# A change to a kernel

A Trainium2 kernel in raw Bass. Each change is traced through the code before it is run; then its result is given, and at the end why.

## The inputs

From the reference program:

~~~python
D_MODEL = 1024
BATCH = 1
SEQ = 1024
DEPTH = 1
D_ATT = D_MODEL // 2
D_SSM = D_MODEL - D_ATT
HEAD_DIM = 64
ATT_HEADS = D_ATT // HEAD_DIM
ATT_KV_HEADS = 2
GQA = ATT_HEADS // ATT_KV_HEADS
KV_DIM = ATT_KV_HEADS * HEAD_DIM
L_CMP = 32
CMP_STRIDE = 16
L_SLC = 64
TOP_N = 8
WIN = 256
QBLK = 128
FORCE_SCORE = 1.0e4
NEG_INF = -1.0e30
SSM_HEAD_DIM = 64
SSM_HEADS = D_SSM // SSM_HEAD_DIM
SSM_GROUPS = 2
HEADS_PER_GROUP = SSM_HEADS // SSM_GROUPS
D_STATE = 128
CONV_W = 4
SSD_CHUNK = 128
D_CONV = D_SSM + 2 * SSM_GROUPS * D_STATE
N_EGROUPS = 4
EXPERTS_PER_GROUP = 4
N_EXPERTS = N_EGROUPS * EXPERTS_PER_GROUP
TOP_K_INNER = 2
D_EXPERT = 256
SPLIT_SIZES = (D_ATT, KV_DIM, KV_DIM, KV_DIM, KV_DIM, KV_DIM, KV_DIM, ATT_HEADS * 3, D_SSM, D_CONV, SSM_HEADS)
D_IN = sum(SPLIT_SIZES)
EPS = 1e-6
kernel_name = "nsa_ssd_hymba_hiermoe_trunk"
~~~

The reference program's inputs, by name, type and shape:

~~~text
x: float32 [1, 1024, 1024]
attn_norm_w: float32 [1, 1024]
w_in: float32 [1, 1024, 2848]
q_norm_w: float32 [1, 64]
k_norm_w: float32 [1, 3, 64]
cmp_pe: float32 [1, 2, 32, 64]
cmp_w1: float32 [1, 2, 2048, 64]
cmp_w2: float32 [1, 2, 64, 64]
attn_out_norm_w: float32 [1, 512]
conv_w: float32 [1, 4, 1024]
conv_b: float32 [1, 1024]
dt_bias: float32 [1, 8]
A_log: float32 [1, 8]
D_skip: float32 [1, 8]
ssm_norm_w: float32 [1, 512]
w_out: float32 [1, 1024, 1024]
ffn_norm_w: float32 [1, 1024]
router_g_w: float32 [1, 1024, 4]
router_g_b: float32 [1, 4]
router_e_w: float32 [1, 1024, 16]
router_e_b: float32 [1, 16]
w_gate: float32 [1, 16, 1024, 256]
w_up: float32 [1, 16, 1024, 256]
w_down: float32 [1, 16, 256, 1024]
~~~

## The kernel

This version passes the check below. Parts that the changes do not touch are left out, as marked.

~~~python
from collections import namedtuple
from contextlib import ExitStack
import concourse.bass as bass
from concourse import mybir
F32 = mybir.dt.float32
BF16 = mybir.dt.bfloat16
I32 = mybir.dt.int32
ACT = mybir.ActivationFunctionType
ALU = mybir.AluOpType
AX = mybir.AxisListType
P = 128
D = 1024
S = 1024
NT = S // P
KD = D // P
HD = 64
NH = 8
NG = 2
GQ = NH // NG
BANK = 512
# ... lines 21 to 28 left out
SH = 8
EPS = 1e-6
NEG = -1.0e30
CMP_COLS = 64
# ... lines 33 to 53 left out
Z_HEAD = 4
def shape_constants():
# ... lines 56 to 75 left out
    rows = np.zeros((NG, CMP_COLS, HD + 17), np.float32)
# ... lines 77 to 82 left out
    rows = np.stack([valid & ~forced, np.where(forced, 1.0e4, np.where(valid, 0.0, -1.0))]).astype(np.float32)
# ... lines 84 to 94 left out
class Names:
    def __init__(self, nc, stack):
        self.nc, self.stack = nc, stack
    def sb(self, name, shape, dt=F32):
        return self.stack.enter_context(self.nc.sbuf_tensor(name, shape, dt))
    def ps(self, name, shape, dt=F32):
        return self.stack.enter_context(self.nc.psum_tensor(name, shape, dt))
    def sem(self, name):
        return self.stack.enter_context(self.nc.semaphore(name))
class Order:
    def __init__(self, engine, sem):
        self.engine, self.sem, self.n = engine, sem, 0
    def mark(self, ins):
        self.n += 1
        ins.then_inc(self.sem, 1)
    def wait(self):
        self.engine.wait_ge(self.sem, self.n)
    def done(self, ins):
        self.mark(ins)
        self.wait()
def build(nc, A, C, out, last="merge"):
    stack = ExitStack()
    with stack:
        N = Names(nc, stack)
        M = {}
# ... lines 120 to 125 left out
def setup_memory(nc, N, M, A, C):
# ... lines 127 to 137 left out
    M["head_rows"] = sb("head_rows", [P, 3, SH])
    M["tri"] = sb("tri", [P, P])
    M["gate_dt"] = sb("gate_dt", [P, NT, 32])
    M["big_u"] = sb("big_u", [P, KD * S])
# ... lines 142 to 162 left out
    M["ps"] = N.ps("ps", [P, 8, BANK])
    M["s_w_out"] = [N.sem("w_out_loaded0"), N.sem("w_out_loaded1")]
    M["dt_steps"] = N.sem("dt_steps")
    M["idx_ready"] = N.sem("slot_index")
    M["s_rows"] = [N.sem("slot_rows0"), N.sem("slot_rows1")]
    M["w_out_scaled"] = N.sem("w_out_scaled")
    M["w_out_sums"] = N.sem("w_out_sums")
    M["h_stored"] = N.sem("h_stored")
    M["s_expert"] = [N.sem(f"expert_loaded{r}") for r in range(RING)]
# ... lines 172 to 184 left out
    M["q_rows"] = N.sem("query_rows")
# ... lines 186 to 189 left out
    at = [0]
# ... lines 191 to 194 left out
        M[name] = view if dt == F32 else view.bitcast(dt)
# ... lines 196 to 228 left out
def project(nc, N, M, A, C, out):
    sem = N.sem
    x_in = M["misc"][:, 0:2048].rearrange("p (b n) -> p b n", b=2)
    xn1 = M["misc"][:, 2048:3072]
    uT = M["big_u"][:, :].rearrange("p (k t) -> p k t", k=KD)
# ... lines 234 to 244 left out
    ps, ident, vecT, qkT = M["ps"], M["ident"], M["vecT"], M["qkT"]
# ... lines 246 to 260 left out
    ord_act, ord_dve, ord_pool = sem("scalar_order1"), sem("vector_order1"), sem("pool_order1")
# ... lines 262 to 291 left out
    def w_sums(p):
        _, a12, a21, _ = w_quarters(p)
        rows = sums_odd if p % 2 else sums_even
# ... lines 295 to 302 left out
    with nc.Block() as block:
        @block.sync
        def _(sp):
# ... lines 306 to 309 left out
            def load_w(n):
# ... lines 311 to 320 left out
                for h in range(2):
                    sp.dma_start(wbuf[:, b, 4 * h:4 * h + 4, :],
                                 w_in[:, 4 * h:4 * h + 4, col:col + BANK]).then_inc(s_w[b], 16)
# ... lines 324 to 328 left out
            sp.dma_start(ident[:, :], C["ident"]).then_inc(s_const, 16)
# ... lines 330 to 344 left out
            for i, name in enumerate(("dt_bias", "A_log", "D_skip")):
                sp.dma_start(M["head_rows"][:, i, :], A[name][0].partition_broadcast(P)).then_inc(s_krows, 16)
            sp.dma_start(M["tri"][:, :], C["tri"]).then_inc(s_krows, 16)
            load_x_weights(0)
            load_w(KVB)
            sp.dma_start(M["behind_win"], C["behind_win"]).then_inc(s_tables, 16)
            sp.dma_start(M["behind"], C["behind"]).then_inc(s_tables, 16)
# ... lines 352 to 354 left out
            sp.dma_start(M["stage_mask"], C["mask_later"]).then_inc(s_stage, 16)
# ... lines 356 to 365 left out
            sp.dma_start(M["v_cmp"][:, 0:HD + 17], C["v_cmp_start"]).then_inc(s_small, 16)
            sp.dma_start(M["score_rows"], C["score_rows"].rearrange("p a b c -> p (a b c)")).then_inc(s_small, 16)
            sp.dma_start(M["before"], C["before"].partition_broadcast(P)).then_inc(s_small, 16)
            sp.dma_start(M["behind_cmp"], C["behind_cmp"].rearrange("p c n -> p (c n)")).then_inc(s_tables, 16)
# ... lines 370 to 512 left out
        def _(act):
# ... lines 514 to 552 left out
            def silu(m):
                act.wait_ge(conv_out, m + 1)
                nc.scalar.activation(conv[:, m, 3:3 + S], acc[:, m % 2, :], ACT.Silu).then_inc(conv_silu, 1)
# ... lines 556 to 573 left out
            for c in range(Z_HEAD):
# ... lines 575 to 577 left out
                if c == 1:
                    act.wait_ge(c_read, 2)
                    nc.scalar.activation(hid[:, :, 0:N_CMP], ps[:, 1, 0:NG * N_CMP].rearrange("e (g n) -> e g n", g=NG),
                                         ACT.Silu, bias=M["pe_bias"][:, 0:1]).then_inc(c_hid, 1)
# ... lines 582 to 636 left out
        def _(dve):
# ... lines 638 to 740 left out
            o.mark(nc.vector.tensor_copy(M["masksb"][:, :], M["stage_mask"]))
            o.mark(nc.vector.tensor_copy(M["identb"][:, :], ident[:, :]))
            dve.wait_ge(conv_silu, KD)
            for quarter in range(4):
                last = transpose_queries(nc, M, 0, quarter)
# ... lines 746 to 758 left out
Parts = namedtuple("Parts", "sync gpsimd tensor scalar vector")
AttReady = namedtuple("AttReady", "z_copied z_tiles rows_done")
CMP, WIN, SEL = range(3)
def attend_groups():
    groups = [(CMP, 0), (WIN, 0)]
    for c in range(NT):
        if c + 1 < NT:
            groups += [(CMP, c + 1), (WIN, c + 1)]
        groups += [(SEL, c)]
    return groups
def key_blocks(br, c):
    return {CMP: [0], WIN: list(range(max(0, c - 2), c + 1)), SEL: list(range(c + 1))}[br]
def score_slots(br, c):
    n = len(key_blocks(br, c))
# ... lines 773 to 779 stand in the diff
    keys = {WIN: M["k_win"], SEL: M["k_sel"]}
    vals = {WIN: M["v_win"], SEL: M["v_sel"]}
    behind_cmp = M["behind_cmp"].rearrange("p (c n) -> p c n", c=NT)
    key_hot = M["key_hot"]
    sel_bias = M["sel_bias"].rearrange("p (b q) -> p b q", b=2)
    uT = M["big_u"][:, :].rearrange("p (k t) -> p k t", k=KD)
    w_z = M["big_w"][:, KD * BANK:].rearrange("p (k n) -> p k n", k=KD)
# ... lines 787 to 790 left out
    by_head = lambda v: v.rearrange("p (g r d) -> p g r d", g=NG, r=GQ)
# ... lines 792 to 794 left out
    before = M["before"].rearrange("p (j i) -> p j i", j=N_BLK)
# ... lines 796 to 804 left out
    z_full, z_copied = sem("z_full"), sem("z_copied")
    rows_done = sem("attention_rows_done")
    ord_dve, ord_act = sem("vector_order2"), sem("scalar_order2")
    dt_sem, head_rows, tri, ones = M["dt_steps"], M["head_rows"], M["tri"], M["ones"]
# ... lines 809 to 812 left out
    J = len(slots)
    first_slot, last_slot = {}, {}
    for j, (gi, br, c, pairs) in enumerate(slots):
        first_slot.setdefault((br, c), j)
# ... lines 817 to 820 left out
    def columns(j):
        gi, br, c, pairs = slots[j]
        return CMP_COLS if br == CMP else len(key_blocks(br, c)) * P
    def place(j, i, g):
        n, pairs = columns(j), slots[j][3]
        if n * len(pairs) <= BANK:
            return ps[:, g, i * n:(i + 1) * n]
        if n <= BANK:
            return ps[:, 2 * i + g, 0:n]
        return ps[:, 2 * g:2 * g + 2, :].rearrange("p b n -> p (b n)")[:, 0:n]
    def weights(j, i, g):
        n = columns(j)
        at = (j % 2) * 2048 + (i * NG + g) * n
        return w_rows[:, at:at + n]
    def blocks_of(j):
        gi, br, c, pairs = slots[j]
        if br == CMP:
            return [(None, r, 0) for r in pairs]
        return [(g, r, b) for i, g, r in heads_of(j) for b in range(len(key_blocks(br, c)))]
    def banks_of(j):
# ... lines 841 to 847 stand in the diff
        copies_before.append(copies_before[-1] + len(banks_of(j)))
    sel_at = {first_slot[SEL, c] - 2: c for c in range(NT // 2, NT)}
    sel_count = {c: i + 1 for i, c in enumerate(sorted(sel_at.values()))}
    prep_at = first_slot[SEL, NT // 2]
    bank_users, copy_use, sel_use, prep_use = [], [], {}, None
    for j in range(J + 2):
        if 1 <= j <= J:
            for k in range(len(banks_of(j - 1))):
                copy_use.append(len(bank_users))
                bank_users.append((wT_done, len(copy_use)))
        if j in sel_at:
            sel_use[sel_at[j]] = len(bank_users)
            bank_users.append((sel_rows, sel_count[sel_at[j]]))
        if j == prep_at:
            prep_use = len(bank_users)
# ... lines 863 to 880 stand in the diff
        select_at[last_slot[CMP, c] + 3] = (c, (0,))
        select_at[last_slot[CMP, c] + 4] = (c, (1, 2))
    def sync(sp):
        sp.wait_ge(z_copied, NT - Z_HEAD)
        for k in range(KD // 2, KD):
            sp.dma_start(M["big_w"][:, k * D:(k + 1) * D], A["w_out"][0, k * P:(k + 1) * P, :]).then_inc(M["s_w_out"][1], 16)
    def tensor(pe):
# ... lines 888 to 891 left out
        def scores(j):
            gi, br, c, pairs = slots[j]
            if j == first_slot[br, c]:
                if br == CMP:
                    pe.wait_ge(q_rows, c + 1)
                elif br == SEL and c in sel_count:
# ... lines 898 to 908 stand in the diff
                        for g in range(NG):
                            rows = slice(g * 64, (g + 1) * 64)
                            nc.tensor.matmul(place(j, i, g)[:, at:at + w], sel_bias[rows, c % 2, :], key_hot[rows, at:at + w],
                                             start=True, stop=False)
                    for g in range(NG):
                        rows = slice(g * 64, (g + 1) * 64)
                        k0 = 0 if br == CMP else key_blocks(br, c)[0] * P + at
                        rhs = k_cmp[rows, :] if br == CMP else keys[br][rows, k0:k0 + w]
                        last = nc.tensor.matmul(place(j, i, g)[:, at:at + w], Q[rows, c % 4, r * P:(r + 1) * P], rhs,
                                                start=not chosen, stop=True)
                last.then_inc(scores_full, 1)
        def transposes(j, k):
# ... lines 921 to 924 left out
            for i in range(len(blocks)):
                at = (j % 2) * 2048 + k * BANK + i * P
                last = nc.tensor.transpose(ps[:, bank, i * P:(i + 1) * P], w_rows[:, at:at + P], ident[:, :])
            last.then_inc(wT_full, 1)
        def values(j, a, b):
            gi, br, c, pairs = slots[j]
            if a == 0:
                if j == first_slot[br, c] and gi >= 1:
# ... lines 933 to 935 left out
            w = HD + 17 if br == CMP else HD + 1
            for x in range(a, b):
                g, r, blk = blocks[x]
                if br == CMP:
                    for g in range(NG):
                        rows = slice(g * 64, (g + 1) * 64)
                        last = nc.tensor.matmul(ps[:, 6 + g, r * w:(r + 1) * w], weightsT(j, 0)[rows, x * P:(x + 1) * P],
                                                v_cmp[rows, 0:w], start=True, stop=True)
                    continue
                at = key_blocks(br, c)
                last = nc.tensor.matmul(ps[:, 6 + g, r * w:(r + 1) * w], weightsT(j, x // 4)[:, (x % 4) * P:(x % 4 + 1) * P],
                                        vals[br][:, at[blk], g, :], start=(blk == 0), stop=(blk == len(at) - 1))
# ... lines 948 to 958 left out
        def z_pieces(a, b):
            for i in range(a, b):
                c, k = Z_HEAD + i // KD, i % KD
                if k == 0 and c >= Z_HEAD + 2:
                    pe.wait_ge(z_copied, c - Z_HEAD - 1)
# ... lines 964 to 967 left out
        for j in range(J + 2):
# ... lines 969 to 973 left out
            if n_v and slots[j - 2][1] == CMP:
                values(j - 2, 0, n_v)
                v = n_v
            if j in piece_at:
                z_pieces(piece_at[j][0], piece_at[j][1])
            if j == J + 1:
                next_tensor(pe)
            for k in range(n_t):
# ... lines 982 to 985 left out
                if k == 0 and j in piece_at:
                    z_pieces(piece_at[j][1], piece_at[j][2])
                transposes(j - 1, k)
            if n_t == 0 and j in piece_at:
                z_pieces(piece_at[j][1], piece_at[j][2])
# ... lines 991 to 996 left out
    def scalar(act):
        o = Order(act, ord_act)
        nc.scalar.activation(M["sg"].rearrange("p (c n) -> p c n", c=NT), M["gate_dt"][:, :, 0:NGATE], ACT.Exp,
                             scale=-1.0).then_inc(gates_exp, 1)
        def exponentials(j):
            gi, br, c, pairs = slots[j]
            for x, (i, g, r) in enumerate(heads_of(j)):
                act.wait_ge(max_ready, heads_before[j] + x + 1)
                w, h = weights(j, i, g), g * GQ + r
# ... lines 1006 to 1013 left out
        for j in range(J + 1):
            if j >= 1:
                copy_weights(j - 1)
            if j < J:
                exponentials(j)
            for c in z_copy_at.get(j, ()):
                act.wait_ge(z_full, c - Z_HEAD + 1)
                nc.scalar.activation(z[:, c, :], ps[:, z_bank(c), :], ACT.Copy).then_inc(z_copied, 1)
            if j == last_slot[SEL, 2]:
                act.wait_ge(dt_sem, 2)
# ... lines 1024 to 1033 stand in the diff
            dve.wait_ge(gates_exp, 1)
            o.done(nc.vector.tensor_scalar(M["sg"], M["sg"], 1.0, None, ALU.add))
            o.done(nc.vector.reciprocal(M["sg"], M["sg"]))
        def queries(c, quarter):
            if quarter == 0 and c >= 4:
                dve.wait_ge(scores_full, pairs_before(last_slot[SEL, c - 4] + 1))
            last = transpose_queries(nc, M, c, quarter)
            if quarter == 3:
                last.then_inc(q_rows, 1)
        def pairs_before(j):
            return heads_before[j] // NG
        def scores_with_distance(j):
            gi, br, c, pairs = slots[j]
            n = columns(j)
            if br == CMP:
                table = behind_cmp[:, c, :]
            else:
                table = M["behind_win"][:, WIN_KEYS - n:] if br == WIN else M["behind"][:, S - n:]
            for i, g, r in heads_of(j):
                h = g * GQ + r
                if g == 0:
                    upto = len(pairs) if n * len(pairs) <= BANK else i + 1
# ... lines 1056 to 1059 left out
        def read_values(gi):
            br, c = groups[gi]
            dve.wait_ge(pv_done, last_slot[br, c] + 1)
            w = HD + 17 if br == CMP else HD + 1
            O = ps[:, 6:8, 0:GQ * w].rearrange("p g (r n) -> p g r n", r=GQ)
            dst, tmp = by_head(o_att[:, c, :]), by_head(M["o_tmp"])
            gate_at = {CMP: 0, SEL: 1, WIN: 2}[br]
            d, f = (v[:, br, :].rearrange("p (g r) -> p g r", g=NG) for v in (den, coef))
            if br == CMP:
# ... lines 1069 to 1073 left out
            fb = f.unsqueeze(3).broadcast_to([P, NG, GQ, HD])
            if br == CMP:
                if c >= NT // 2:
                    o.mark(nc.vector.tensor_tensor(imp_h.rearrange("p (g r j) -> p g r j", g=NG, r=GQ), O[:, :, :, HD + 1:w],
                                                   d.unsqueeze(3).broadcast_to([P, NG, GQ, N_BLK]), ALU.mult))
                o.done(nc.vector.tensor_tensor(dst, O[:, :, :, 0:HD], fb, ALU.mult))
                dve.sem_inc(o_read, 1)
            else:
# ... lines 1082 to 1084 left out
                if gi == len(groups) - 1:
                    dve.sem_inc(rows_done, 1)
        def select(c, step):
            all4 = [P, NG, N_BLK, N_BLK]
            sc, im = (v.rearrange("p (g j) -> p g j", g=NG) for v in (score, imp))
            si, sj = sc.unsqueeze(2).broadcast_to(all4), sc.unsqueeze(3).broadcast_to(all4)
            g3, e3 = (v.rearrange("p (g j i) -> p g j i", g=NG, j=N_BLK) for v in (gt, eq))
            row = lambda a: score_rows[:, a, c, :].unsqueeze(1).broadcast_to([P, NG, N_BLK])
            if step == 0:
                o.done(nc.vector.tensor_reduce(im, imp_h.rearrange("p (g r j) -> p g j r", g=NG, r=GQ), AX.X, ALU.add))
                o.done(nc.vector.tensor_tensor(sc, im, row(0), ALU.mult))
                o.done(nc.vector.tensor_tensor(sc, sc, row(1), ALU.add))
                o.mark(nc.vector.tensor_tensor(g3, si, sj, ALU.is_gt))
            elif step == 1:
                o.done(nc.vector.tensor_tensor(e3, si, sj, ALU.is_equal))
                o.done(nc.vector.tensor_tensor(e3, e3, before.unsqueeze(1).broadcast_to(all4), ALU.mult))
            else:
                if sel_count[c] > 1:
                    dve.wait_ge(sel_full, sel_count[c] - 1)
                o.done(nc.vector.tensor_tensor(gt, gt, eq, ALU.add))
                o.done(nc.vector.tensor_reduce(rank, gt.rearrange("p (x i) -> p x i", i=N_BLK), AX.X, ALU.add))
                nc.vector.tensor_scalar(M["sel01"].rearrange("p (g j) -> p g j", g=NG)[:, :, 0:N_BLK],
                                        rank.rearrange("p (g j) -> p g j", g=NG), float(TOP_N) - 0.5, None, ALU.is_lt)\
                    .then_inc(sel_ready, 1)
# ... lines 1109 to 1112 left out
        def ssd_constants():
            prep = Order(dve, prep_steps)
            bank = 4 + prep_use % 2
            dve.wait_ge(prep_full, 1)
            prep.mark(nc.vector.tensor_scalar(flat(2), ps[:, bank, 0:64], -1.0, None, ALU.mult))
            prep.mark(nc.vector.tensor_copy(flat(4), ps[:, bank, 0:64]))
            prep.done(nc.vector.tensor_copy(flat(5), ps[:, bank, 64:128]))
            nc.vector.tensor_tensor(flat(3), flat(5), flat(4), ALU.subtract).then_inc(dt_sem, 1)
            dve.wait_ge(dt_sem, 7)
            nc.vector.tensor_copy(flat(6)[:, 0:1], flat(3)[:, 0:1]).then_inc(dt_sem, 1)
        for j in range(J + 2):
            if j < J:
# ... lines 1125 to 1136 stand in the diff
                if (br, c) == (SEL, 1):
                    o.done(nc.vector.tensor_tensor(part(0), M["gate_dt"][:, :, NGATE:],
                                                   head_rows[:, 0, :].unsqueeze(1).broadcast_to([P, NT, SH]), ALU.add))
                    nc.vector.tensor_scalar(flat(1), flat(0), 0.0, None, ALU.max).then_inc(dt_sem, 1)
# ... lines 1141 to 1143 left out
                if (br, c) == (SEL, 3):
                    dve.wait_ge(dt_sem, 3)
                    nc.vector.tensor_tensor(flat(0), flat(0), flat(1), ALU.add).then_inc(dt_sem, 1)
                    dve.wait_ge(dt_sem, 4)
                    nc.vector.tensor_scalar(flat(6), flat(0), -1.0, None, ALU.mult).then_inc(dt_sem, 1)
# ... lines 1149 to 1154 stand in the diff
                ssd_constants()
    return Parts(sync, None, tensor, scalar, vector), AttReady(z_copied, NT - Z_HEAD, rows_done)
SsdReady = namedtuple("SsdReady", "x_read b_read cb_read dec_read y_read y_ready")
def ssd(nc, N, M, A, C, out):
    sem = N.sem
    ps, ident, identb, conv, z, tri = M["ps"], M["ident"], M["identb"], M["conv"], M["z"], M["tri"]
    u = M["big_u"]
    x_dt = u[:, 0:1024].rearrange("p (b h d) -> p b h d", b=2, h=SH)
    x_decay = u[:, 1024:2048].rearrange("p (b h d) -> p b h d", b=2, h=SH)
    x_skip = u[:, 2048:3072].rearrange("p (b h d) -> p b h d", b=2, h=SH)
    mT = u[:, 3072:5120].rearrange("p (b h l) -> p b h l", b=2, h=SH)
    decT = u[:, 5120:7168].rearrange("p (b h l) -> p b h l", b=2, h=SH)
    b_nat = u[:, 7168:7680].rearrange("p (b g n) -> p b g n", b=2, g=NG)
    state = u[:, 7680:8192].rearrange("p (h d) -> p h d", h=SH)
    y = M["misc"][:, 0:1024].rearrange("p (b h d) -> p b h d", b=2, h=SH)
# ... lines 1170 to 1175 left out
    dt, a, neg_cs, decay, e_cs, e_tot, tmp = (part(i) for i in range(7))
# ... lines 1177 to 1179 left out
    prep_done = sem("ssd_constants_ready")
    dt_sem = M["dt_steps"]
    pre_full = sem("chunk_operands_full")
    x_read, b_read, cb_read, dec_read = sem("x_natural_read"), sem("b_natural_read"), sem("cb_read"), sem("decay_read")
    y_full, y_read = sem("y_full"), sem("y_read")
# ... lines 1185 to 1192 stand in the diff
            sp.dma_start(M["big_w"][:, k * D:(k + 1) * D], A["w_out"][0, k * P:(k + 1) * P, :]).then_inc(M["s_w_out"][0], 16)
    def gpsimd(pool, AT):
        pool.wait_ge(AT.z_copied, AT.z_tiles)
        nc.gpsimd.memset(u[:, 7680:8192], 0.0).then_inc(set_up, 1)
# ... lines 1197 to 1202 left out
    def operands(pe, c):
        tok = slice(3 + c * P, 3 + (c + 1) * P)
        if c >= 1:
            pe.wait_ge(x_read, c)
        for m in range(4):
            nc.tensor.transpose(ps[:, X_BANK, m * P:(m + 1) * P], conv[:, m, tok], ident[:, :])
        if c >= 1:
            pe.wait_ge(b_read, c)
            pe.wait_ge(cb_read, NG * c)
        for g in range(NG):
            nc.tensor.transpose(ps[:, CB_BANK, g * P:(g + 1) * P], conv[:, 4 + g, tok], ident[:, :])
        for g in range(NG):
            nc.tensor.matmul(ps[:, CB_BANK, (2 + g) * P:(3 + g) * P], conv[:, 4 + g, tok], conv[:, 6 + g, tok],
                             start=True, stop=True)
        if c >= 1:
            pe.wait_ge(dec_read, NG * c)
        for g in range(NG):
            o = ps[:, DEC_BANK + g, :]
            nc.tensor.matmul(o, identb[:, :], M["masksb"][:, :].unsqueeze(1).broadcast_to([P, GQ, P]),
                             start=True, stop=True, skip_group_check=True)
            for r in range(GQ):
                last = nc.tensor.matmul(o[:, r * P:(r + 1) * P],
# ... lines 1225 to 1231 stand in the diff
                operands(pe, c + 1)
            else:
                first_tile()
            if c >= 1:
                pe.wait_ge(y_read, c)
                pe.wait_ge(st_ready, c)
                for g in range(NG):
                    nc.tensor.matmul(ps[:, YO_BANK, g * GW:(g + 1) * GW], conv[:, 6 + g, tok],
                                     state[:, g * GQ:(g + 1) * GQ, :], start=True, stop=True)
            pe.wait_ge(b_read, c + 1)
            pe.wait_ge(cb_read, NG * (c + 1))
            for h in range(SH):
# ... lines 1244 to 1249 stand in the diff
                                            x_decay[:, c % 2, g * GQ:(g + 1) * GQ, :], start=True, stop=True)
                last.then_inc(st_full, 1)
    def scalar(act, AT, first_scales, first_copies, next_copies):
        ss_att, rs_att = M["ss_att"], M["rs_att"]
        ss_ssm, rs_ssm = M["ss_ssm"], sm[:, 480:496]
        o = Order(act, ord_act)
        act.wait_ge(dt_sem, 8)
        for i in (3, 4, 5):
            nc.scalar.activation(flat(i), flat(i), ACT.Exp).then_inc(prep_done, 1)
# ... lines 1259 to 1263 left out
        for c in range(NT):
            act.wait_ge(pre_full, c + 1)
            if c >= 2:
                act.wait_ge(y_full, c - 1)
                act.wait_ge(st_full, c - 1)
            nc.scalar.activation(b_nat[:, c % 2, :, :], ps[:, CB_BANK, 0:2 * P].rearrange("p (g n) -> p g n", g=NG),
                                 ACT.Copy).then_inc(b_read, 1)
            for g in range(NG):
                for r in range(GQ):
                    h = g * GQ + r
                    last = nc.scalar.activation(decT[:, c % 2, h, :], ps[:, DEC_BANK + g, r * P:(r + 1) * P], ACT.Exp,
                                                bias=neg_cs[:, c, h:h + 1])
                last.then_inc(dec_read, 1)
# ... lines 1277 to 1282 stand in the diff
                    o.done(nc.scalar.activation(att_junk, M["o_att"][:, i, :], ACT.Square, accum_out=ss_att[:, i:i + 1]))
            if c == 5:
                o.done(nc.scalar.activation(rs_att, ss_att, ACT.Ln, scale=1.0 / 512, bias=M["eps"][:, 0:1]))
# ... lines 1286 to 1289 left out
        first_copies()
        square(NT - 2)
        next_copies()
# ... lines 1293 to 1320 stand in the diff
            dve.wait_ge(y_full, c + 1)
            dve.wait_ge(x_read, c + 1)
            o.done(nc.vector.tensor_tensor(yb, ps[:, YD_BANK, :].rearrange("p (h d) -> p h d", h=SH), x_skip[:, b],
                                           ALU.add))
            if c >= 1:
                o.done(nc.vector.tensor_tensor(x_skip[:, b], ps[:, YO_BANK, :].rearrange("p (h d) -> p h d", h=SH),
                                               heads(e_cs[:, c, :]), ALU.mult))
            dve.sem_inc(y_read, 1)
            if c + 1 < NT:
                o.done(nc.vector.tensor_tensor(state, state, heads(e_tot[:, c, :]), ALU.mult))
                dve.wait_ge(st_full, c + 1)
                nc.vector.tensor_tensor(state, state, ps[:, ST_BANK, :].rearrange("p (h d) -> p h d", h=SH),
# ... lines 1333 to 1350 stand in the diff
            last = nc.vector.transpose(dst[j * 32:(j + 1) * 32, :, i * 32:(i + 1) * 32],
                                       src[i * 32:(i + 1) * 32, :, j * 32:(j + 1) * 32])
    return last
# ... lines 1354 to 1363 left out
def experts(nc, N, M, A, C, out, places_ready):
    sem = N.sem
    ps = M["ps"]
    w = M["big_w"]
    at = [0]
    def pair(n):
        at[0] += 2 * n
        return w[:, at[0] - 2 * n:at[0]].rearrange("p (b n) -> p b n", b=2)
    xg, xT_, hid, silu, hT_ = pair(D), pair(D), pair(D_EXP), pair(D_EXP), pair(D_EXP)
    acc, y = (M["big_u"][:, i * 2 * D:(i + 1) * 2 * D].rearrange("p (b n) -> p b n", b=2) for i in range(2))
# ... lines 1374 to 1381 left out
    idx_ready, ready = M["idx_ready"], sem("experts_ready")
# ... lines 1383 to 1387 left out
    y_full, y_ready = sem("slot_y_full"), sem("slot_y_ready")
    def over_slots(engine, step):
        for s in range(SLOTS_HEAD):
            if s == 1:
                engine.wait_ge(places_ready, 1)
            step(s, s % 2, s)
        last = engine.value_load(M["last_slot"], min_val=PAIRS // P, max_val=SLOTS - 1)
        with engine.Fori(0, LOOP_PAIRS) as i:
            with engine.If(i * 2 + SLOTS_HEAD < last):
                step(i * 2 + SLOTS_HEAD, 1, SLOTS_HEAD)
                step(i * 2 + SLOTS_HEAD + 1, 0, SLOTS_HEAD)
        return last
    def sync(sp):
        s_w = M["s_expert"]
        sp.sem_inc(y_full, 1)
        def expert_is_there(e):
            sp.wait_ge(s_w[e % RING], 48 * (e // RING + 1))
            sp.sem_inc(ready, 1)
# ... lines 1406 to 1409 left out
        for e in range(3, N_EXP):
            if e >= RING:
                end = sp.value_load(M["expert_end"][0:1, e - RING:e - RING + 1], min_val=0, max_val=SLOTS)
            if e >= RING:
                expert_is_there(e - 2)
                sp.wait_ge(y_full, end + 1)
# ... lines 1416 to 1419 left out
    def gpsimd(pool):
# ... lines 1421 to 1449 left out
        def step(s, b, first):
# ... lines 1451 to 1473 left out
    def tensor(pe):
# ... lines 1475 to 1490 left out
        def gate_up(s, b, first, turn, at):
            pe.wait_ge(ready, turn)
# ... lines 1493 to 1505 left out
        def down(s, b, at, read=None):
# ... lines 1507 to 1514 left out
            last.then_inc(y_full, 1)
        def step(s, b, first):
# ... lines 1517 to 1529 left out
    def scalar(act):
        nc.scalar.preload_act_table(ACT.Silu)
        def activate(s, b, first):
# ... lines 1533 to 1535 left out
            nc.scalar.activation(silu[:, b, :], ps[:, 2 + b, 0:D_EXP], ACT.Silu).then_inc(silu_ready, 1)
        def evacuate_h(s, b, first):
            act.wait_ge(ht_full, s + 1)
            if first >= 2:
                act.wait_ge(y_full, s)
            nc.scalar.activation(hT_[:, b, :], ps[:, b, 0:D_EXP], ACT.Copy).then_inc(ht_ready, 1)
        def step(s, b, first):
# ... lines 1543 to 1552 left out
    def vector(dve):
# ... lines 1554 to 1564 left out
        def add_sums(s, b, first):
            dve.wait_ge(s_acc[b], (s + (2 - b)) * 8)
            dve.wait_ge(y_full, s + 2)
# ... lines 1568 to 1571 left out
        def step(s, b, first):
# ... lines 1573 to 1582 left out
def merge(nc, N, M, A, C, out):
    sem = N.sem
    ps, ident = M["ps"], M["ident"]
# ... lines 1586 to 1593 left out
    at = [5120]
# ... lines 1595 to 1604 left out
    before = before_.rearrange("p (j i) -> p j i", j=N_BLK)
# ... lines 1606 to 1613 left out
    both, both_sum = cols_bf16(P), cols_bf16(N_EXP)
# ... lines 1615 to 1619 left out
    assert at[0] <= 7680
# ... lines 1621 to 1631 left out
    def cat_sums(p):
        _, a12, a21, _ = quarters(p)
        rows = [o_att[:, 2 * p + i, :].rearrange("p (k t) -> p k t", k=4) for i in range(2)]
        return rows[0], rows[1], a21, a12
# ... lines 1636 to 1663 left out
    hT_full, hT_evac = [sem("hT_full0"), sem("hT_full1")], [sem("hT_ready0"), sem("hT_ready1")]
    act_plan = sem("scalar_plan_steps")
    counts_in, counts_out = sem("pair_counts_in"), sem("pair_counts_full")
    tok_in, tok_out, tok_copied = sem("token_operands"), sem("token_table_full"), sem("token_table_ready")
# ... lines 1668 to 1675 stand in the diff
        @block.sync
        def _(sp):
            def load_x(c):
# ... lines 1679 to 1681 left out
            AT.sync(sp)
            sp.wait_ge(AR.rows_done, 1)
            SS.sync(sp)
# ... lines 1685 to 1687 left out
            sp.wait_ge(R.cb_read, NG * NT)
# ... lines 1689 to 1692 left out
            sp.dma_start(edges, C["slot_edges"]).then_inc(s_route, 16)
            sp.dma_start(iota, C["iota"]).then_inc(s_route, 16)
            sp.dma_start(token, C["token_up"]).then_inc(s_route, 16)
            sp.dma_start(tri_strict, C["tri_strict"]).then_inc(s_route, 16)
            sp.dma_start(before_, C["before"].partition_broadcast(P)).then_inc(s_route, 16)
            sp.wait_ge(R.y_ready, NT)
# ... lines 1699 to 1716 left out
        def _(pool):
            SS.gpsimd(pool, AR)
            o = Order(pool, summed)
            for p in range(1, PAIRS_T):
# ... lines 1721 to 1725 left out
                o.mark(nc.gpsimd.tensor_tensor(s2, s1, a11, ALU.subtract))
# ... lines 1727 to 1738 left out
        def _(pe):
            def first_cat_transposes():
                pe.wait_ge(cat_ready, 3)
                pe.wait_ge(R.x_read, NT)
                pe.wait_ge(R.b_read, NT)
                pe.wait_ge(R.cb_read, NG * NT)
# ... lines 1745 to 1825 left out
            def first_tile():
                first_cat_transposes()
                pe.wait_ge(M["w_out_scaled"], KD)
                pe.wait_ge(R.dec_read, NG * NT)
# ... lines 1830 to 1833 left out
            def first_products(p):
# ... lines 1835 to 1840 left out
                h_transposes(f, 1)
                h_transposes(f, 0)
                product(p, 1, 0, 2)
# ... lines 1844 to 1850 stand in the diff
            attention_transposes(2)
            pe.wait_ge(R.y_read, NT)
            h_transposes(0, 0)
            first_pair(1, 0, 0, KD)
# ... lines 1855 to 1958 left out
        def _(dve):
# ... lines 1960 to 2000 left out
            def choose(a, b):
# ... lines 2002 to 2034 left out
                o.wait()
# ... lines 2036 to 2201 left out
def kernel(**inputs):
# ... lines 2203 to 2206 left out
    arrays, A, C = {}, {}, {}
    for name, a in inputs.items():
        a = np.ascontiguousarray(a)
        arrays[f"in_{name}"] = a
        A[name] = nc.dram_tensor(f"in_{name}", a.shape, mybir.dt.from_np(a.dtype), kind="ExternalInput").ap()
    for name, a in shape_constants().items():
        a = np.ascontiguousarray(a)
        arrays[f"const_{name}"] = a
        C[name] = nc.dram_tensor(f"const_{name}", a.shape, mybir.dt.from_np(a.dtype), kind="ExternalInput").ap()
# ... lines 2216 to 2218 left out
~~~

## The check

Each version is built for the chip and then run in the instruction-level simulator with its race detector on. The run must end, and the outputs must be finite and agree with the reference within bounds. A version can fail by a data race, a semaphore race, a deadlock, NaN or inf, wrong values, a read of memory that it has not written, or a refusal by the build. The simulator fills memory that was never written with NaN and refuses most reads of bytes that still belong to an earlier tile. The race detector takes semaphore waits and drains, with what follows from them, as order. Queue order serves between TensorE's matmuls and transposes, except in the row-tile case below; on another engine it does not order a compute instruction's write after an earlier compute instruction's read, whatever the distance. It also counts as data races, when nothing orders them, two engines on one PSUM bank and 32-partition quadrant, reads included; two matmuls from different row tiles of one tiling mode into one bank and quadrant; and two Pool instructions in which different Q7 cores both read or both write the same 16 partitions, the cores being counted from each operand's start partition. A wait on an engine's compute instruction covers its earlier compute instructions. Most reads of SBUF or PSUM bytes last written under another tensor's name are refused, padding included.

## Change 1, to the kernel above

~~~diff
--- before.py
+++ after.py
@@ -773,7 +773,7 @@
     if n == 1:
         return [[0, 1, 2, 3]]
     return [[0, 1], [2, 3]] if n <= 4 else [[0], [1], [2], [3]]
-def attend(nc, N, M, A, C, out, next_tensor):
+def attend(nc, N, M, A, C, out, next_tensor, next_vector):
     sem = N.sem
     ps, ident, identb, Q, qn = M["ps"], M["ident"], M["identb"], M["Q"], M["qn"]
     k_cmp, v_cmp = M["k_cmp"], M["v_cmp"]
@@ -841,7 +841,8 @@
         blocks = blocks_of(j)
         return [blocks[i:i + 4] for i in range(0, len(blocks), 4)]
     def weightsT(j, k):
-        return uT[:, 4 * ((J - 1 - j) % 2) + k, 0:BANK]
+        at = ((4096, 6144, 4608, 6656) if (J - 1 - j) % 2 == 0 else (0, 1024, 2048, 3072))[k]
+        return M["big_u"][:, at:at + BANK]
     heads_before, copies_before = [0], [0]
     for j in range(J):
         heads_before.append(heads_before[-1] + len(heads_of(j)))
@@ -863,18 +864,18 @@
             bank_users.append((dt_sem, 7))
     queries_at = {0: [(1, 0), (1, 1)], 1: [(1, 2), (1, 3)]}
     for c in range(1, NT - 1):
-        j0, n = first_slot[WIN, c], first_slot[CMP, c + 1] - first_slot[WIN, c]
+        j0, n = first_slot[CMP, c], first_slot[CMP, c + 1] - first_slot[CMP, c]
         for quarter in range(4):
             queries_at.setdefault(j0 + quarter * n // 4, []).append((c + 1, quarter))
     first_wide = first_slot[WIN, 2]
     n_pieces = (NT - Z_HEAD) * KD
     piece_at, done = {}, 0
-    for j in range(first_wide):
-        n = n_pieces * (j + 1) // first_wide - done
+    for j in range(first_wide - 1):
+        n = n_pieces * (j + 1) // (first_wide - 1) - done
         piece_at[j], done = (done, done + (n + 1) // 2, done + n), done + n
     z_copy_at = {}
     for c in range(Z_HEAD, NT):
-        z_copy_at.setdefault(next(j for j in range(first_wide) if piece_at[j][2] >= (c - Z_HEAD + 1) * KD), []).append(c)
+        z_copy_at.setdefault(next(j for j in piece_at if piece_at[j][2] >= (c - Z_HEAD + 1) * KD), []).append(c)
     z_bank = lambda c: 2 + c % 2
     select_at = {}
     for c in sel_count:
@@ -898,11 +899,11 @@
                     pe.wait_ge(sel_rows, sel_count[c])
             if j >= 1:
                 pe.wait_ge(max_ready, heads_before[j])
-            if j == first_wide:
-                pe.wait_ge(z_copied, NT - Z_HEAD)
             n = columns(j)
             chosen = br == SEL and c in sel_count
             for i, r in enumerate(pairs):
+                if j == first_wide and i == 1:
+                    pe.wait_ge(z_copied, NT - Z_HEAD)
                 for at in range(0, n, BANK):
                     w = min(BANK, n - at)
                     if chosen:
@@ -1024,10 +1025,6 @@
                 o.mark(nc.scalar.activation(head_rows[:, 1, :], head_rows[:, 1, :], ACT.Exp))
                 o.done(nc.scalar.activation(flat(0), flat(6), ACT.Exp, scale=-1.0))
                 nc.scalar.activation(flat(0), flat(0), ACT.Ln, bias=1.0).then_inc(dt_sem, 1)
-        act.wait_ge(z_copied, NT - Z_HEAD)
-        zs = z[:, Z_HEAD - 1:NT, :]
-        nc.scalar.activation(zs, zs, ACT.Silu)
-        nc.scalar.preload_act_table_set("natural_log_exp_and_others")
     def vector(dve):
         o = Order(dve, ord_dve)
         def gates():
@@ -1125,12 +1122,8 @@
                 scores_with_distance(j)
             if j == 0:
                 gates()
-            if j in select_at:
-                c, steps = select_at[j]
-                for step in steps:
-                    select(c, step)
-            for c, quarter in queries_at.get(j, ()):
-                queries(c, quarter)
+            if j == J + 1:
+                next_vector(dve)
             if j >= 2 and (j == J + 1 or slots[j - 2][0] != slots[j - 1][0]):
                 gi, br, c, pairs = slots[j - 2]
                 read_values(gi)
@@ -1149,6 +1142,12 @@
                     dve.wait_ge(dt_sem, 5)
                     nc.vector.tensor_tensor(part(1), part(6), head_rows[:, 1, :].unsqueeze(1).broadcast_to([P, NT, SH]),
                                             ALU.mult).then_inc(dt_sem, 1)
+            if j in select_at:
+                c, steps = select_at[j]
+                for step in steps:
+                    select(c, step)
+            for c, quarter in queries_at.get(j, ()):
+                queries(c, quarter)
             if j in sel_at:
                 selection_to_rows(sel_at[j])
             if j == prep_at:
@@ -1185,8 +1184,8 @@
     st_full, st_ready = sem("new_states_full"), sem("state_ready")
     y_ready = sem("y_ready")
     ready = SsdReady(x_read, b_read, cb_read, dec_read, y_read, y_ready)
-    ord_dve, ord_act = sem("vector_order3"), sem("scalar_order3")
-    set_up = sem("ssd_set_up")
+    ord_dve, ord_act, in_steps = sem("vector_order3"), sem("scalar_order3"), sem("first_chunk_steps")
+    set_up, z_ready = sem("ssd_set_up"), sem("z_silu_done")
     X_BANK, CB_BANK, DEC_BANK, YD_BANK, YO_BANK, ST_BANK = 0, 1, 2, 4, 5, 6
     def sync(sp):
         for k in range(KD // 2):
@@ -1225,7 +1224,7 @@
                                         a[:, c, g * GQ + r:g * GQ + r + 1].broadcast_to([P, P]), tri[:, :],
                                         start=False, stop=True, skip_group_check=True)
         last.then_inc(pre_full, 1)
-    def tensor(pe, first_tile):
+    def tensor(pe, AT, first_tile):
         for c in range(NT):
             tok = slice(3 + c * P, 3 + (c + 1) * P)
             if c + 1 < NT:
@@ -1244,6 +1243,8 @@
                 last = nc.tensor.matmul(ps[:, YD_BANK, h * HD:(h + 1) * HD], mT[:, c % 2, h, :], x_dt[:, c % 2, h, :],
                                         start=True, stop=True)
             last.then_inc(y_full, 1)
+            if c == 0:
+                pe.wait_ge(AT.rows_done, 1)
             if c + 1 < NT:
                 for g in range(NG):
                     last = nc.tensor.matmul(ps[:, ST_BANK, g * GW:(g + 1) * GW], b_nat[:, c % 2, g, :],
@@ -1277,6 +1278,10 @@
             if c >= 2:
                 square(c - 2)
             if c == 0:
+                act.wait_ge(AT.z_copied, AT.z_tiles)
+                zs = z[:, Z_HEAD - 1:NT, :]
+                nc.scalar.activation(zs, zs, ACT.Silu).then_inc(z_ready, 1)
+                nc.scalar.preload_act_table_set("natural_log_exp_and_others")
                 act.wait_ge(AT.rows_done, 1)
             if c < 4:
                 for i in (2 * c, 2 * c + 1):
@@ -1293,28 +1298,31 @@
         square(NT - 1)
         o.done(nc.scalar.activation(rs_ssm[:, 8:16], ss_ssm[:, 8:16], ACT.Ln, scale=1.0 / 256, bias=M["eps"][:, 0:1]))
         o.done(nc.scalar.activation(rs_ssm[:, 8:16], rs_ssm[:, 8:16], ACT.Exp, scale=-0.5))
+    def heads(v):
+        return v.unsqueeze(2).broadcast_to([P, v.shape[1], HD])
+    def chunk_in(dve, o, c):
+        dve.wait_ge(pre_full, c + 1)
+        b = c % 2
+        if c >= 2:
+            dve.wait_ge(y_full, c - 1)
+            dve.wait_ge(st_full, c - 1)
+        xs = ps[:, X_BANK, :].rearrange("p (h d) -> p h d", h=SH)
+        o.mark(nc.vector.tensor_tensor(x_dt[:, b], xs, heads(dt[:, c, :]), ALU.mult))
+        nc.vector.tensor_tensor(x_skip[:, b], xs, heads(M["head_rows"][:, 2, :]), ALU.mult).then_inc(x_read, 1)
+        o.wait()
+        o.done(nc.vector.tensor_tensor(x_decay[:, b], x_dt[:, b], heads(decay[:, c, :]), ALU.mult))
+        dve.wait_ge(b_read, c + 1)
+        for g in range(NG):
+            dve.wait_ge(dec_read, NG * c + g + 1)
+            nc.vector.tensor_tensor(mT[:, b, g * GQ:(g + 1) * GQ, :], decT[:, b, g * GQ:(g + 1) * GQ, :],
+                                    ps[:, CB_BANK, (2 + g) * P:(3 + g) * P].unsqueeze(1).broadcast_to([P, GQ, P]),
+                                    ALU.mult).then_inc(cb_read, 1)
+    def first_vector(dve):
+        dve.wait_ge(prep_done, 3)
+        dve.wait_ge(set_up, 1)
+        chunk_in(dve, Order(dve, in_steps), 0)
     def vector(dve, next_transposes):
         o = Order(dve, ord_dve)
-        rows = M["head_rows"]
-        def heads(v):
-            return v.unsqueeze(2).broadcast_to([P, v.shape[1], HD])
-        def chunk_in(c):
-            dve.wait_ge(pre_full, c + 1)
-            b = c % 2
-            if c >= 2:
-                dve.wait_ge(y_full, c - 1)
-                dve.wait_ge(st_full, c - 1)
-            xs = ps[:, X_BANK, :].rearrange("p (h d) -> p h d", h=SH)
-            o.mark(nc.vector.tensor_tensor(x_dt[:, b], xs, heads(dt[:, c, :]), ALU.mult))
-            nc.vector.tensor_tensor(x_skip[:, b], xs, heads(rows[:, 2, :]), ALU.mult).then_inc(x_read, 1)
-            o.wait()
-            o.done(nc.vector.tensor_tensor(x_decay[:, b], x_dt[:, b], heads(decay[:, c, :]), ALU.mult))
-            dve.wait_ge(b_read, c + 1)
-            for g in range(NG):
-                dve.wait_ge(dec_read, NG * c + g + 1)
-                nc.vector.tensor_tensor(mT[:, b, g * GQ:(g + 1) * GQ, :], decT[:, b, g * GQ:(g + 1) * GQ, :],
-                                        ps[:, CB_BANK, (2 + g) * P:(3 + g) * P].unsqueeze(1).broadcast_to([P, GQ, P]),
-                                        ALU.mult).then_inc(cb_read, 1)
         def chunk_out(c):
             b = c % 2
             yb = y[:, b]
@@ -1333,18 +1341,17 @@
                                         ALU.add).then_inc(st_ready, 1)
             if c >= 1:
                 o.done(nc.vector.tensor_tensor(yb, yb, x_skip[:, b], ALU.add))
+            if c == Z_HEAD - 1:
+                dve.wait_ge(z_ready, 1)
             nc.vector.tensor_tensor(o_ssm[:, c, :].rearrange("p (h d) -> p h d", h=SH), yb,
                                     z[:, c, :].rearrange("p (h d) -> p h d", h=SH), ALU.mult).then_inc(y_ready, 1)
-        dve.wait_ge(prep_done, 3)
-        dve.wait_ge(set_up, 1)
-        chunk_in(0)
         for c in range(NT):
             if c + 1 < NT:
-                chunk_in(c + 1)
+                chunk_in(dve, o, c + 1)
             else:
                 next_transposes()
             chunk_out(c)
-    return Parts(sync, gpsimd, tensor, scalar, vector), ready, lambda pe: operands(pe, 0)
+    return Parts(sync, gpsimd, tensor, scalar, vector), ready, lambda pe: operands(pe, 0), first_vector
 def transpose_chunks(nc, dst, src):
     for i in range(P // 32):
         for j in range(P // 32):
@@ -1668,8 +1675,8 @@
     w_in, w_full = sem("weight_operands"), sem("weight_table_full")
     places_ready = sem("slot_places_ready")
     ord_dve, ord_act = sem("vector_order4"), sem("scalar_order4")
-    SS, R, ssd_first_tensor = ssd(nc, N, M, A, C, out)
-    AT, AR = attend(nc, N, M, A, C, out, ssd_first_tensor)
+    SS, R, ssd_first_tensor, ssd_first_vector = ssd(nc, N, M, A, C, out)
+    AT, AR = attend(nc, N, M, A, C, out, ssd_first_tensor, ssd_first_vector)
     rs_att = M["rs_att"]
     E = experts(nc, N, M, A, C, out, places_ready)
     with nc.Block() as block:
@@ -1844,7 +1851,7 @@
                 route(f)
                 product(p, 1, 2, 4)
             AT.tensor(pe)
-            SS.tensor(pe, first_tile)
+            SS.tensor(pe, AR, first_tile)
             first_pair(0, 1, 0, KD)
             pe.wait_ge(att_transposed, 1)
             pe.wait_ge(cat_transposed, 1)
~~~

### Trace

1. Hunks in order.
 - `attend` gains `next_vector`.
 - `weightsT` changes its columns of `big_u`.
 - `queries_at` starts at `first_slot[CMP, c]`; z pieces end one slot earlier; `z_copy_at` follows.
 - The `z_copied` wait moves to pair `i == 1` of slot `first_wide`.
 - The Silu of `z[:, 3:8]` and the table preload leave `attend`'s scalar part and enter `ssd`'s at `c == 0`, with new `z_ready`.
 - DVE calls `next_vector` at `J + 1` before `read_values`; `select` and `queries` move behind `read_values`.
 - PE waits on `rows_done` before the first `ST_BANK` product.
 - `chunk_in` gets an order argument; `first_vector` uses new semaphore `in_steps`. `chunk_out(3)` waits on `z_ready`. Call sites follow.

2. Slot table. CMP0=0, WIN0=1, CMP1=2, WIN1=3-4, SEL0=5, CMP2=6, WIN2=7-8, SEL1=9-10, CMP3=11, WIN3=12-13, SEL2=14-15, CMP4=16, WIN4=17-18, SEL3=19-20, CMP5=21, WIN5=22-23, SEL4=24-27, CMP6=28, WIN6=29-30, SEL5=31-34, CMP7=35, WIN7=36-37, SEL6=38-41, SEL7=42-45. So J=46 and `first_wide`=7.

3. `weightsT`. Even parity of J-1-j covers 4096:5120 and 6144:7168; odd covers 512 columns at 0, 1024, 2048, 3072. The two sets are disjoint, so double buffering holds. Do 4608 and 6656 destroy `uT`? They are k=4 and k=6, tokens 512-1023, which the z pieces still read. Pieces k=2 and 3 need more than 8 blocks. WIN0 and SEL0 have 8, WIN1 and SEL1 slots have 8, WIN2 has 2·2·3=12. The first such slot is 7, of even parity (38), so the hazard would be real at slot 7. Its scalar copy follows the PE transposes of slot 7, issued at PE iteration 8, while the pieces end at iteration 5. The Trainium skill's TensorE page says matmuls start and complete in program order, and the copy reads a bank those transposes fill under `last.then_inc(wT_full, 1)`. Closed.

4. Pieces. Running totals over j=0..5 are 5, 10, 16, 21, 26, 32. `z_copy_at` gives c=4 at 1, c=5 at 2, c=6 at 4, c=7 at 5. Tile 6 begins at piece 16 (j=3) and waits `z_copied` 1, from scalar iteration 1; tile 7 begins at piece 24 (j=4) and waits 2, from scalar iteration 2. These scalar iterations need only PE iterations up to 2. No cycle.

5. Banks 2 and 3. z uses `2 + c % 2`. Slot 6 has 64·4=256 columns and stays in banks 0, 1. Slot 7 has n=384, so `2 * i + g` gives banks 0, 1 for i=0 and 2, 3 for i=1. The wait is exactly before i=1, and `z_copied` 4 comes from scalar iteration 5, independent of slot 7. Closed.

6. Queries. c=1 gives tile 2 at j=2,3,4,5, needed at slot 6. For c=6, j0=28, n=7 gives 28, 29, 31, 33, needed at 35. Overwriting `Q[:, c % 4]` for tiles 4, 5, 6, 7 starts at 11, 16, 21, 28 and waits for scores of SEL0..SEL3, ending at 5, 10, 15, 20. The wait on `scores_full` is retained and cannot close a cycle. The body of `transpose_queries` and the placement of `qn` are left out.

7. Select behind `read_values`. For c=4, step 0 runs at 19 and steps 1, 2 at 20. At 20 the WIN4 result (last slot 18) is now read between step 0 and step 1, so `gt` lives across it. That read writes `dst`, `M["o_tmp"]` and `den`/`coef` slices, while `imp_h` is written only for CMP. Whether `gt` shares bytes with `o_tmp` lies in left-out lines. In time, the selections finish at 20, 25, 32, 39 against `sel_at` 22, 29, 36, 40. The reads at 20, 25, 32 and 39 need PE iterations of the same number only, so tile 7 is also in time.
 The reused name `c` does no harm: the `(br, c)` tests stand inside the `read_values` block, which assigns it anew.

8. Chunk 0 against live weights. `chunk_in(0)` writes 0:512, 1024:1536, 2048:2560 and 3072:4096; scalar writes 5120:6144 and 7168:7424. Slot 45 (even) lives in 4096:5120 and 6144:7168: untouched. Slot 44 (odd) lies under `x_dt`, `x_decay`, `x_skip` and `mT`, but its values are issued at PE iteration 46 and `next_tensor` at 47. `dve.wait_ge(pre_full, c + 1)` covers them. Chunk 1 writes `mT` 4096:5120 and `decT` 6144:7168 only after `pre_full` 2, behind the values of slot 45. The state at 7680:8192 is unaffected.

9. Deadlock at the seam? DVE at 47 needs `prep_done` 3, `set_up` 1, `pre_full` 1, `b_read` 1, `dec_read` 2. Scalar gives `prep_done`, `b_read` and `dec_read` before its own `rows_done` wait. PE gives `pre_full` before the last values. The left-out lines 1259-1263 sit between `prep_done` and the loop. DVE then reads the last group, whose `pv_done` PE reaches without a new DVE wait: slot 45 is not the first of SEL7. Next comes `rows_done`. PE's `operands(1)` needs `x_read` 1, `cb_read` 2, both already given. The PE wait for `rows_done` stands after `y_full` 1. No cycle.

10. PSUM at the seam. DVE now reads banks 6, 7 after giving `cb_read`, so `cb_read` no longer protects bank 6 from the `ST_BANK` product. `pe.wait_ge(AT.rows_done, 1)` stands before that product and replaces the lost order. The Trainium skill's PSUM page asks for guarding by bank and quadrant; that is what this wait does. Bank 4 takes YD for chunk 0 after `b_read`, which is behind scalar's last weight copies. DVE reads bank 1 only after `b_read`, so it does not meet scalar there. The last lines before `dve.sem_inc(rows_done, 1)` are left out, but scalar already squares `o_att` after the same signal.

11. Silu. Tiles 0-2 are outside `z[:, Z_HEAD - 1:NT, :]`. `chunk_out` for 0-2 therefore needs nothing new; c=3 waits `z_ready` 1, and later chunks follow that wait on the same engine. The input wait `AT.z_copied` 4 moved along. Scalar reaches Silu without anything from chunk 3. Table order now has Exp before Silu; the skill's ScalarE page says the back end loads the set before an activation that needs it, and the preload still follows Silu.

12. Order objects. `Order(dve, in_steps)` counts 1 for `x_dt`, waits 1, then 2 for `x_decay`. `ord_dve` of `ssd` starts at 0 with `chunk_in(1)`; no count crosses between them. `x_skip` of chunk 0 is read after `dve.wait_ge(x_read, c + 1)`. `mT` is read by PE after `cb_read` 2, given behind the completed `x_decay`. `heads`, `dt`, `decay` and `mT` are all in the scope of `ssd`; call signatures match.

13. Weighing. No printed line shows a fault. The riskiest new access is the `ST_BANK` product in bank 6 against the late `read_values`, closed by `pe.wait_ge(AT.rows_done, 1)`; next is the overlap at 4608, closed by PE order and `wT_full`. What remains is aliasing in left-out lines, chiefly `gt` with `o_tmp`. The forecast is that the version passes.

Verdict before the run: it passes the check (chance of passing: 88 in 100).

### Result

The version passed the check. It also gave the right result on a Trainium2 chip.

## Why change 1 passed

A near version failed with a data race:

~~~text
PsumBankConflict: PSUM bank conflict (core 0): PE WRITE(ps) and the earlier DVE READ(ps) both use PSUM bank 6, partitions 0-31, and nothing orders them: the earlier instruction is DVE instruction #831 and engine PE is only synchronized with DVE instructions through #828.
Prior Instruction I-6962 : DVE TensorTensor wait:S[vector_order2]>=118 out=[dt.float32@big_w_set+1716:[[8192, 128], [1, 512]]] in=[dt.float32@ps_set+3072:[[4096, 128], [512, 2], [65, 4], [1, 64]], dt.float32@big_w_set+3732:[[8192, 128], [1, 8], [0, 64]]] op=AluOpType.mult  update:S[values_read]++1
[cut]
~~~

From that version to this one:

~~~diff
--- before.py
+++ after.py
@@ -1225,5 +1225,5 @@
                                         start=False, stop=True, skip_group_check=True)
         last.then_inc(pre_full, 1)
-    def tensor(pe, first_tile):
+    def tensor(pe, AT, first_tile):
         for c in range(NT):
             tok = slice(3 + c * P, 3 + (c + 1) * P)
@@ -1244,4 +1244,6 @@
                                         start=True, stop=True)
             last.then_inc(y_full, 1)
+            if c == 0:
+                pe.wait_ge(AT.rows_done, 1)
             if c + 1 < NT:
                 for g in range(NG):
@@ -1850,5 +1852,5 @@
                 product(p, 1, 2, 4)
             AT.tensor(pe)
-            SS.tensor(pe, first_tile)
+            SS.tensor(pe, AR, first_tile)
             first_pair(0, 1, 0, KD)
             pe.wait_ge(att_transposed, 1)
~~~

The change makes DVE run `next_vector(dve)`, chunk 0 of `chunk_in`, before the last `read_values`. PE's waits on `x_read` and `cb_read` then no longer cover that read of banks 6 and 7, although `ST_BANK` is 6. In the kernel before, `read_values` came before `chunk_in(0)`, so `pe.wait_ge(cb_read, NG * (c + 1))` covered it. Now `pe.wait_ge(AT.rows_done, 1)` orders the read before the first `ST_BANK` matmul.

The near version differs by that wait and by passing `AR` to it. Its message names a DVE multiply reading `ps_set+3072`. That is 6·512, two banks, four runs of 64 at step 65, which fits `O[:, :, :, 0:HD]` for a branch with `HD + 1` columns. PE is synchronized only through DVE #828, likely the second `cb_read` increment, and the read is #831. The PE write is likely the chunk 0 `ST_BANK` matmul; the message does not name its line.

The rule is that two engines on one bank and quadrant need an order, reads included. It comes from the message, and the Trainium skill's PSUM page says the same of the hardware.

The trace in hindsight. The forecast was right. Step 10 decided it: it saw that `cb_read` no longer covers the late read of banks 6 and 7 and named the wait that does, as the near run confirms. Recounted: 46 slots, piece totals 5, 10, 16, 21, 26, 32, the `big_u` ranges, and selections ending at 20, 25, 32, 39. Steps 6, 7, 9 and 10 left doubts on unprinted lines: `transpose_queries`, `gt` against `o_tmp`, the scalar lines after `prep_done`, and the lines before `rows_done`. The pass settles these for the checker, and the correct chip run found no harm in them.

To carry over. When a consumer's last PSUM read is moved behind increments that another engine waits on, check whether those waits were what ordered that engine's next write to the same bank and quadrant, and look for a wait on a signal given after the moved read.
